# A change to a kernel

A Trainium2 kernel in raw Bass. Each change is traced through the code before it is run; then its result is given, and at the end why.

## The inputs

From the reference program:

~~~python
D_MODEL = 1024
BATCH = 1
SEQ = 1024
DEPTH = 2
N_MEM = 256
HEAD_DIM = 64
N_DIL_HEADS = 12
DIL_WIDTH = N_DIL_HEADS * HEAD_DIM
DIL_PATTERNS = ((128, 1), (512, 4), (2048, 16))
BLOCK = 128
N_SGU_GROUPS = 12
SGU_GROUP_DIM = 64
SGU_WIDTH = N_SGU_GROUPS * SGU_GROUP_DIM
CHUNK = 128
N_MEM_HEADS = 4
MEM_WIDTH = N_MEM_HEADS * HEAD_DIM
MIX_WIDTH = DIL_WIDTH + MEM_WIDTH
D_FF = ((-(-8 * D_MODEL // 3) + 255) // 256) * 256
DN_ALPHA = (2 * DEPTH) ** 0.25
DN_BETA = (8 * DEPTH) ** -0.25
N_A = (DEPTH + 1) // 2
N_B = DEPTH // 2
IN_A = 3 * DIL_WIDTH + MEM_WIDTH
IN_B = 2 * SGU_WIDTH + MEM_WIDTH
LN_EPS = 1e-5
kernel_name = "hybrid_dilated_gmlp_memory_deepnorm"
_drawn_inputs = setup_inputs
def setup_inputs(seed: int = 0) -> dict:
    key = jax.random.key(seed)
    ks = jax.random.split(key, 18)
    f32 = jnp.float32
    D = D_MODEL
    def nrm(k, shape, scale):
        return jax.random.normal(k, shape, f32) * scale
    return {
        "x": nrm(ks[0], (BATCH, SEQ, D), 1.0),
        "mem": nrm(ks[1], (BATCH, N_MEM, D), 1.0),
        "a_w_in": nrm(ks[2], (N_A, D, IN_A), D ** -0.5),
        "b_w_in": nrm(ks[3], (N_B, D, IN_B), D ** -0.5),
        "sgu_ln_g": 1.0 + nrm(ks[4], (N_B, SGU_WIDTH), 0.02),
        "sgu_ln_b": nrm(ks[5], (N_B, SGU_WIDTH), 0.02),
        "sgu_w_s": nrm(ks[6], (N_B, N_SGU_GROUPS, CHUNK, CHUNK), CHUNK ** -0.5),
        "sgu_b_s": 1.0 + nrm(ks[7], (N_B, N_SGU_GROUPS, CHUNK), 0.02),
        "w_mem_kv": nrm(ks[8], (DEPTH, D, 2 * MEM_WIDTH), D ** -0.5),
        "w_out": nrm(ks[9], (DEPTH, MIX_WIDTH, D), DN_BETA * MIX_WIDTH ** -0.5),
        "ln_mix_g": 1.0 + nrm(ks[10], (DEPTH, D), 0.02),
        "ln_mix_b": nrm(ks[11], (DEPTH, D), 0.02),
        "w_gate": nrm(ks[12], (DEPTH, D, D_FF), D ** -0.5),
        "w_up": nrm(ks[13], (DEPTH, D, D_FF), D ** -0.5),
        "w_down": nrm(ks[14], (DEPTH, D_FF, D), DN_BETA * D_FF ** -0.5),
        "ln_ffn_g": 1.0 + nrm(ks[15], (DEPTH, D), 0.02),
        "ln_ffn_b": nrm(ks[16], (DEPTH, D), 0.02),
    }
def setup_inputs(seed=0):
    import zlib
    import numpy as np
    out = dict(_drawn_inputs(seed))
    spreads = {}
    factors = {}
    for name, (base, spread) in spreads.items():
        noise = np.random.default_rng([zlib.crc32(name.encode()), seed]).standard_normal(out[name].shape)
        drawn = base * np.exp(spread * noise) if base else spread * noise
        out[name] = __import__('jax').numpy.asarray(drawn.astype(out[name].dtype))
    for name, factor in factors.items():
        out[name] = (out[name] * factor).astype(out[name].dtype)
    return out
~~~

## The kernel

This version passes the check below. Parts that the changes do not touch are left out, as marked.

~~~python
import numpy as np
import concourse.bass as bass
import concourse.mybir as mybir
F32 = mybir.dt.float32
F32R = mybir.dt.float32r
ALU = mybir.AluOpType
ACT = mybir.ActivationFunctionType
P = 128
S = 1024
D = 1024
M = 256
HD = 64
NT = S // P
KT = D // P
DIL_W = 768
MEM_W = 256
NDP = DIL_W // P
NMP = MEM_W // P
FF = 2816
NG = DIL_W // HD
NCH = FF // (2 * P)
# ... lines 22 to 27 left out
QSCALE = HD ** -0.5
U_MEM = (0, 98)
U_DIL = 6
U_V, U_U = 104, 110
U_OUT = (24, 116)
U_FFN = (32, 124)
U_END = 190
KB = 1024
A_XTH, A_XTL, A_XR = 0, 32 * KB, 64 * KB
A_WH, A_WL, A_RAW = 96 * KB, 120 * KB, 144 * KB
A_MV, A_MO, A_X = 152 * KB, 176 * KB, 184 * KB
A_SMALL = 206 * KB
def tables():
# ... lines 41 to 45 left out
    bias = np.where(count > 0, np.log(np.maximum(count, 1)) - slopes[:, None, None].astype(np.float64) * d, -1e30)
    return bias.astype(np.float32), np.eye(P, dtype=np.float32)
def build(nc, a, out):
    base = -(-nc.sbuf_base // 64) * 64
    def at(name, shape, dt, off):
        return nc.alloc_sbuf_tensor_at(name, shape, dt, offset=base + off)
    sems = {}
    def sem(name):
        if name not in sems:
            sems[name] = nc.alloc_semaphore(name)
        return sems[name]
    XTh = at("XTh", [P, KT, S], F32R, A_XTH)
    XTl = at("XTl", [P, KT, S], F32R, A_XTL)
    XR = at("XR", [P, NT, D], F32, A_XR)
# ... lines 60 to 68 left out
    memTh = at("memTh", [P, KT, M], F32R, A_MV)
    memTl = at("memTl", [P, KT, M], F32R, A_MV + 8 * KB)
    memraw = at("memraw", [P, 2, D], F32, A_MV + 16 * KB)
    class MemBuf:
# ... lines 73 to 80 left out
        zero = at("mzero", [P, M], F32, A_X + 18 * KB)
    class DilBuf:
        Qh = at("dQh", [P, 2, S], F32R, A_XR)
        Ql = at("dQl", [P, 2, S], F32R, A_XR + 8 * KB)
        Vh = at("dVh", [P, NT, 192], F32R, A_XR + 16 * KB)
        Vl = at("dVl", [P, NT, 192], F32R, A_XR + 22 * KB)
        RB = at("dRB", [P, 2, 2, HD], F32, A_XR + 28 * KB)
        RSb = at("dRS", [P, 2 * P], F32, A_XR + 29 * KB)
        Pb = at("dP", [P, 3, S], F32, A_X)
# ... lines 90 to 95 stand in the diff
    hid = at("hid", [P, 2, 512], F32, A_MO + 4 * KB)
    V = at("V", [P, NT, DIL_W], F32, A_MV)
    WSh = at("WSh", [P, NG, P], F32R, A_X)
    WSl = at("WSl", [P, NG, P], F32R, A_X + 6 * KB)
    wsraw = at("wsraw", [P, NG, P], F32, A_X + 12 * KB)
    sgb = at("sgb", [P, 2, DIL_W], F32, A_X + 12 * KB)
    VSh = at("VSh", [P, 2, NT, HD], F32R, A_X + 12 * KB)
    VSl = at("VSl", [P, 2, NT, HD], F32R, A_X + 16 * KB)
    ub = at("ub", [P, 2, M], F32, A_X + 20 * KB)
    small_at = [A_SMALL]
    def small(name, shape):
        n = 4 * int(np.prod(shape[1:]))
        t = at(name, shape, F32, small_at[0])
        small_at[0] += -(-n // 32) * 32
        return t
    ident = small("ident", [P, P])
    mneg = small("mneg", [P, 16])
    den = small("den", [P, 16])
    rden = small("rden", [P, 16])
    st = small("st", [P, NT, 3, 6])
    mv = small("mv", [P, NT, 2])
# ... lines 117 to 122 stand in the diff
    ps = nc.alloc_psum_tensor("ps", [P, 8 * 512], F32)
    def bank(b, n=512, off=0):
        return ps[:, 512 * b + off:512 * b + off + n]
    def cols(w, c0):
        return w[:, bass.ds(c0, P)].rearrange("(k p) c -> p k c", p=P)
    def load(sp, u, src):
        if not (isinstance(u, int) and u < RS):
            sp.wait_ge(split_done, u - RS + 1)
# ... lines 131 to 135 left out
        sp.dma_start(dst, src).then_inc(raw_landed[slot], 16)
    load.turn = 0
    split_done = sem("split_done")
    raw_landed = [sem(f"raw_landed{i}") for i in range(RS)]
    def used(u, c=None):
        for L in range(2):
# ... lines 142 to 159 left out
            return sem("vproj_product"), NT * ((u - U_V) // 2 + 1)
        return sem("uproj_product"), NT * ((u - U_U) // 2 + 1)
    def slot_of(u):
        if u < U_OUT[0]:
            return u % 3
        if u < U_MEM[1]:
            return u % WS
        return [2, 3, 4, 0, 1, 2][u - U_MEM[1]] if u < U_V else (u - U_V) % WS
    def user_before(u):
        return max((v for v in range(u) if slot_of(v) == slot_of(u)), default=None)
    def split(pool, u, before=None, turn=None, rounds=None, slot=None):
        if slot is None:
            slot = slot_of(u)
            before = user_before(u) if before is None else before
        turn = u % RS if turn is None else turn
        pool.wait_ge(raw_landed[turn], 16 * (u // RS + 1) if rounds is None else 16 * rounds)
        if before is not None:
            pool.wait_ge(*(before if isinstance(before, tuple) else used(before)))
        nc.gpsimd.tensor_tensor(Wh[:, slot, :], raw[:, turn, :], zcol[:, 0:1].to_broadcast([P, UNIT]),
                                ALU.add).then_inc(high_done, 1)
        pool.wait_ge(high_done, u + 1)
        nc.gpsimd.tensor_tensor(Wl[:, slot, :], raw[:, turn, :], Wh[:, slot, :].bitcast(F32),
                                ALU.subtract).then_inc(split_done, 1)
# ... lines 183 to 189 left out
    def rows_in(dst, slot, xh, xl, lo, n):
        for k in range(KT):
            wh, wl = wtile(slot, k)
            mm = three(dst, wh, wl, xh[:, k, lo:lo + n], xl[:, k, lo:lo + n], k == 0, k == KT - 1)
# ... lines 194 to 197 left out
        return M if kind == "mem" else P * (tile_of(n)[0] + 1)
# ... lines 199 to 209 left out
    def blocks(kind, it, i):
        s, lo, nk, _, last = it
        return nk - 1 if kind == "dil" and last and i == 0 else nk
    def pair_names(kind):
        def g(name, value=None):
            s = sem(f"{kind}_{name}")
            return s if value is None else (s, value)
# ... lines 217 to 226 left out
    def qk_pe(pe, kind, j, u, slots):
# ... lines 228 to 230 left out
        if what == "k" and kind == "mem":
            mm = rows_in(bank(b, M), slots[un], memTh, memTl, 0, M)
        else:
            mm = rows_in(bank(b), slots[un], XTh, XTl, h * 512, 512)
        mm.then_inc(sem(f"{kind}_qk_proj"), 1)
    def qk_act(act, kind, pi, j):
# ... lines 237 to 240 left out
        if what == "q":
            for hd in range(2):
                r = slice(HD * hd, HD * hd + HD)
                nc.scalar.activation(bf.Qh[r, hd, h * 512:h * 512 + 512], bank(b)[r, :], ACT.Copy,
                                     scale=QSCALE).then_inc(g("q_high"), 1)
# ... lines 246 to 265 left out
    def pair_pe(pe, kind, pi, u, slots, fill):
# ... lines 267 to 272 left out
        def scores(n):
# ... lines 274 to 278 left out
            for i in range(1 if w <= 512 else 2):
                dst = bank(2 * (n % 2) + i, nb)
                ks = slice(i * nb, (i + 1) * nb)
                q0 = slice(qt * P, (qt + 1) * P)
                mm = three(dst, bf.Qh[:, hd, q0], bf.Ql[:, hd, q0], Kh[:, ks], Kl[:, ks], True, True)
            mm.then_inc(g("scores"), 1)
        def turn(i, ab):
            s, lo, nk, first, last = its[i]
# ... lines 287 to 290 left out
            for k in range(blocks(kind, its[i], ab)):
                mm = nc.tensor.transpose(bank(4 + ab, P, k * P),
                                         bf.Pb[:, (2 * s + ab) % 3, (lo + k) * P:(lo + k + 1) * P], ident[:, :])
            mm.then_inc(g("turned"), 1)
        def pv(i):
            s, lo, nk, first, last = its[i]
# ... lines 297 to 305 left out
            for k in range(nk):
                mm = three(dst, bf.Vh[:, lo + k, HD * hd:HD * hd + P], bf.Vl[:, lo + k, HD * hd:HD * hd + P],
# ... lines 308 to 310 left out
            if hd == 1 and last:
                pe.wait_ge(*g("rden_wide", pi * 4 + c + 1))
                for q in range(2):
                    mm = nc.tensor.transpose(bank(6 + c % 2, P, 256 + q * P),
                                             bf.RB[:, q, :, :].rearrange("p a d -> p (a d)"), ident[:, :])
                mm.then_inc(g("rden_turned"), 1)
        def values(h):
            if h == 0:
                pe.wait_ge(split_done, u + 3)
            if kind == "mem":
                mm = rows_in(bank(4, M), slots[2], memTh, memTl, 0, M)
            else:
                mm = rows_in(bank(4 + h), slots[2], XTh, XTl, h * 512, 512)
# ... lines 324 to 333 left out
        for t in range(Kn // P):
            mm = nc.tensor.transpose(bank(6 + t // 4, P, (t % 4) * P), bf.vT[:, t * P:(t + 1) * P], ident[:, :])
            if t % 4 == 3 or t == Kn // P - 1:
                mm.then_inc(g("v_turned"), 1)
        for i, (s, lo, nk, first, last) in enumerate(its):
# ... lines 339 to 353 left out
    def pair_act(act, kind, pi, fill, beside=lambda i: None):
# ... lines 355 to 394 left out
        for i, (s, lo, nk, first, last) in enumerate(its):
# ... lines 396 to 411 left out
    def pair_dve(dve, kind, pi, dst, fill, beside=lambda i: None):
# ... lines 413 to 425 left out
        def logits(n):
# ... lines 427 to 433 left out
            if kind == "dil":
                if n == 0 or n == 2:
                    dve.wait_ge(*g(f"bias_landed{hd}", (pi + 1) * 16))
                bias = bf.B[:, hd, S - P - qt * P:S - P - qt * P + w]
            else:
                bias = bf.zero[:, :]
            nc.vector.memset(tick[:, n:n + 1], 0.0)
            o = bf.Pb[:, n % 3, 0:w]
            if w > 512:
                bias = bias.rearrange("p (a c) -> p a c", a=2)
# ... lines 444 to 446 left out
        def pt_low(i, ab):
            dve.wait_ge(*g("pt_high", pi * 2 * NI + 2 * i + ab + 1))
            k = blocks(kind, its[i], ab)
            nc.vector.tensor_tensor(PTl[:, i % 2, 0:k, ab, :], bank(4 + ab, k * P).rearrange("p (k q) -> p k q", q=P),
                                    PTh[:, i % 2, 0:k, ab, :].bitcast(F32), ALU.subtract).then_inc(g("pt_low"), 1)
# ... lines 452 to 466 left out
        def mix(c):
            dve.wait_ge(*g("rden_copied", pi * 4 + c + 1))
            nc.vector.tensor_tensor(dst(pi, c), bank(6 + c % 2, 256), bf.RSb[:, :], ALU.mult).then_inc(g("mixed"), 1)
# ... lines 470 to 473 left out
        for i, (s, lo, nk, first, last) in enumerate(its):
# ... lines 475 to 494 left out
    def mem_dst(pi, c):
# ... lines 496 to 498 left out
    def turn_pe(pe, g, t, src, nk=KT, bb=0):
        if t >= 2:
            pe.wait_ge(*g("xt_low", t - 1))
        b = bb + 2 * (t % 2)
        for k in range(nk):
            mm = nc.tensor.transpose(bank(b + k // 4, P, (k % 4) * P), src[:, k * P:(k + 1) * P], ident[:, :])
        mm.then_inc(g("xt_turned"), 1)
# ... lines 506 to 508 left out
    def turn_act(act, g, t, nk=KT, bb=0, high=XTh):
        act.wait_ge(*g("xt_turned", t + 1))
        nc.scalar.activation(high[:, 0:nk, t * P:(t + 1) * P], turned(t, nk, bb), ACT.Copy).then_inc(g("xt_high"), 1)
    def turn_dve(dve, g, t, nk=KT, bb=0, high=XTh, low=XTl):
        dve.wait_ge(*g("xt_high", t + 1))
        nc.vector.tensor_tensor(low[:, 0:nk, t * P:(t + 1) * P], turned(t, nk, bb),
                                high[:, 0:nk, t * P:(t + 1) * P].bitcast(F32), ALU.subtract).then_inc(g("xt_low"), 1)
    def acc_pe(pe, g, c, u, lhs, slots, ready, after=None):
        pe.wait_ge(split_done, u + 2)
        for t in range(NT):
            ready(t)
            for h in range(2):
                n = 2 * t + h
                if not (isinstance(c, int) and c * 16 + n < 4):
                    pe.wait_ge(*g("added", c * 16 + n - 3 + g.credit))
                for k in range(2):
                    lh, ll = lhs(k, t)
                    mm = three(bank(4 + n % 4), lh, ll, Wh[:, slots[k], h * 512:(h + 1) * 512],
                               Wl[:, slots[k], h * 512:(h + 1) * 512], k == 0, k == 1)
                mm.then_inc(g("product"), 1)
            if after:
                after(t)
    def acc_dve(dve, g, c, t, scaled=None):
        for h in range(2):
            n = 2 * t + h
            dve.wait_ge(*g("product", c * 16 + n + 1))
            x = XR[:, t, h * 512:(h + 1) * 512]
            if scaled:
# ... lines 537 to 557 stand in the diff
                for h in range(2):
                    nc.vector.bn_stats(st[:, t, h, :], XR[:, t, h * 512:(h + 1) * 512]).then_inc(g("ln_self"), 1)
                nself += 2
                dve.wait_ge(*g("ln_self", nself))
                nc.vector.bn_aggr(mv[:, t, :], st[:, t, 0:2, :].rearrange("p a b -> p (a b)")).then_inc(g("stats"), 1)
            if 1 <= t <= NT:
                q = t - 1
                dve.wait_ge(*g("root", t))
                nc.vector.reciprocal(rstd[:, q:q + 1], rstd[:, q:q + 1]).then_inc(g("ln_self"), 1)
                nself += 1
# ... lines 568 to 578 stand in the diff
            if 1 <= t <= NT:
                q = t - 1
# ... lines 581 to 596 stand in the diff
            eng.dma_start(dst[:, i, :], w.rearrange("(a n) -> a n", a=1).to_broadcast([P, n])).then_inc(g("gb_landed"), 16)
    class Names:
        def __init__(self, phase, rises=(), layer=0, credit=0):
            self.phase, self.rises, self.layer, self.credit = phase, dict(rises), layer, credit
# ... lines 601 to 608 stand in the diff
    gi = Names("in")
    gm = [Names("memory", {"xt_turned": 2, "xt_high": 2, "xt_low": 2}, L) for L in range(2)]
    go = [Names("out", OUT, L) for L in range(2)]
    gf = [Names("ffn", FFN, L, 4) for L in range(2)]
    def ffn_slots(L):
        return [slot_of(U_FFN[L] + j) for j in range(6)]
    def ffn_pe(pe, L, c, first, last):
        g = gf[L]
# ... lines 617 to 626 stand in the diff
                    pe.wait_ge(split_done, u + 2 * m + 2)
# ... lines 628 to 640 stand in the diff
        act.wait_ge(*g("gated", c * 4 + i - 2 + 1 + 2))
        nc.scalar.activation(silu[:, i % 2, :], bank(2 * (i % 2)), ACT.Silu).then_inc(g("silu"), 1)
    def ffn_high(act, L, c, i):
        g = gf[L]
        h, m = i // 2, i % 2
        act.wait_ge(*g("gated", c * 4 + i + 1 + 2))
        nc.scalar.activation(hidh[:, m, h * 512:(h + 1) * 512], hid[:, i % 2, :], ACT.Copy).then_inc(g("hid_high"), 1)
    def ffn_gated(dve, L, c, i):
        g = gf[L]
        dve.wait_ge(*g("silu", c * 4 + i + 1))
        dve.wait_ge(*g("up", c * 4 + i + 1))
        dve.wait_ge(*g("hid_low", c * 4 + i - 2 + 1 + 2))
        nc.vector.tensor_tensor(hid[:, i % 2, :], silu[:, i % 2, :], bank(2 * (i % 2) + 1),
                                ALU.mult).then_inc(g("gated"), 1)
    def ffn_low(dve, L, c, i):
        g = gf[L]
        h, m = i // 2, i % 2
        dve.wait_ge(*g("hid_high", c * 4 + i + 1))
# ... lines 659 to 677 stand in the diff
        if t == 0:
            pe.wait_ge(split_done, u + 2 * j + 2)
        if n >= 4:
            pe.wait_ge(*g("gelu", n - 3))
        s0 = slot_of(u + 2 * j)
        dst = bank(n % 4, M).rearrange("p (a c) -> p a c", c=P)
        for k in range(KT):
            mm = three(dst, XTh[:, k, t * P:(t + 1) * P], XTl[:, k, t * P:(t + 1) * P],
                       Wh[:, s0:s0 + 2, k * P:(k + 1) * P], Wl[:, s0:s0 + 2, k * P:(k + 1) * P],
                       k == 0, k == KT - 1)
        mm.then_inc(g("product"), 1)
    def channels(n):
        return V[:, n % NT, (n // NT) * M:(n // NT + 1) * M]
    MIX_AT = {3: (0, 1, 2, 3), 4: (4, 5), 5: (6, 7), 6: (8, 9), 7: (10, 11)}
    def turn_ws(pe):
        pe.wait_ge(*gsg("lower", 1))
        for i in range(NG):
            mm = nc.tensor.transpose(bank(4 + i // 4, P, (i % 4) * P), wsraw[:, i, :], ident[:, :])
        mm.then_inc(gsg("ws_turned"), 1)
# ... lines 697 to 716 left out
    def sgu_turn(pe, t):
        pe.wait_ge(*gsg("gate", NG))
        pe.wait_ge(*gup("gated", 2 * NT + t + 1))
        turn_pe(pe, gup, t, V[:, t, :], DIL_W // P, 4)
    def sgu_act(act):
        act.wait_ge(sem("mem_mixed"), 8 * NMP + 1)
        act.dma_start(wsraw[:, :, :], a["sgu_w_s"][0].rearrange("g t s -> t g s")).then_inc(gsg("ws_landed"), 16)
        with nc.allow_non_contiguous_dma(reason="1536 biases, once"):
            act.dma_start(bst[:, :], a["sgu_b_s"][0].rearrange("g t -> t g")).then_inc(gsg("bs_landed"), 16)
        for n in range(3 * NT):
            act.wait_ge(*gvp("product", n + 1))
            nc.scalar.activation(channels(n), bank(n % 4, M), ACT.Gelu_apprx_tanh).then_inc(gvp("gelu"), 1)
            if n == 9:
                act.wait_ge(*gsg("ws_turned", 1))
                nc.scalar.activation(WSh[:, :, :], ps[:, 2048:2048 + NG * P].rearrange("p (g t) -> p g t", t=P),
                                     ACT.Copy).then_inc(gsg("ws_high"), 1)
                load_gb(act, gsg, a["sgu_ln_g"][0], a["sgu_ln_b"][0], sgb)
            if n >= 2 * NT and n % 4 == 3:
                t0 = n % NT - 3
                act.wait_ge(*gsg("stats", t0 + 4))
                nc.scalar.activation(rstd[:, t0:t0 + 4], mv[:, t0:t0 + 4, 1], ACT.Sqrt,
                                     bias=eps[:, 0:1]).then_inc(gsg("root"), 1)
        def gelu(n):
            act.wait_ge(*gup("product", n + 1))
            if n >= 2:
                act.wait_ge(*gup("gated", n - 1))
            nc.scalar.activation(ub[:, n % 2, :], bank(n % 4, M), ACT.Gelu_apprx_tanh).then_inc(gup("gelu"), 1)
        gelu(0)
        gelu(1)
        for n in sorted(MIX_AT):
            for i in MIX_AT[n]:
                if i == 0:
                    act.wait_ge(*gsg("shifted", NT))
# ... lines 750 to 756 left out
        def turn(t):
            ts = slice(t * P, (t + 1) * P)
            turn_act(act, gup, t, DIL_W // P, 4)
            nc.scalar.activation(XTh[:, 6:8, ts], MO[:, :, ts], ACT.Copy).then_inc(gup("mo_high"), 1)
# ... lines 761 to 766 left out
    def sgu_dve(dve):
        for n in range(3 * NT):
            j, t = n // NT, n % NT
            dve.wait_ge(*gvp("gelu", n + 1))
            nc.vector.bn_stats(st[:, t, j, :], channels(n)).then_inc(gsg("partial"), 1)
            if n == 10:
                dve.wait_ge(*gsg("ws_high", 1))
                nc.vector.tensor_tensor(WSl[:, :, :], ps[:, 2048:2048 + NG * P].rearrange("p (g t) -> p g t", t=P),
                                        WSh[:, :, :].bitcast(F32), ALU.subtract).then_inc(gsg("ws_low"), 1)
            if j == 2:
                dve.wait_ge(*gsg("partial", n + 1))
                nc.vector.bn_aggr(mv[:, t, :], st[:, t, :, :].rearrange("p a b -> p (a b)")).then_inc(gsg("stats"), 1)
                if t % 4 == 3:
# ... lines 780 to 784 left out
                    for q in range(t0, t0 + 4):
                        nc.vector.tensor_scalar(V[:, q, :], V[:, q, :], mv[:, q, 0:1], rstd[:, q:q + 1], ALU.subtract,
                                                ALU.mult).then_inc(gsg("normed"), 1)
                        dve.wait_ge(*gsg("normed", q + 1))
                        nc.vector.tensor_tensor(V[:, q, :], V[:, q, :], sgb[:, 0, :], ALU.mult).then_inc(gsg("gained"), 1)
        dve.wait_ge(*gsg("bs_landed", 16))
        def gate(i):
            dve.wait_ge(*gsg("spatial", i + 1))
            nc.vector.tensor_scalar(V[:, :, i * HD:(i + 1) * HD], bank(4 + i % 4).rearrange("p (t c) -> p t c", c=HD),
                                    bst[:, i:i + 1], None, ALU.add).then_inc(gsg("gate"), 1)
        def gated(n):
            dve.wait_ge(*gup("gelu", n + 1))
            dve.wait_ge(*gsg("gate", 4 * (n // NT) + 4))
            nc.vector.tensor_tensor(channels(n), channels(n), ub[:, n % 2, :], ALU.mult).then_inc(gup("gated"), 1)
        for n in sorted(MIX_AT):
            for i in MIX_AT[n]:
                dve.wait_ge(*gsg("v_high", i + 1))
                nc.vector.tensor_tensor(VSl[:, i % 2, :, :], V[:, :, i * HD:(i + 1) * HD],
                                        VSh[:, i % 2, :, :].bitcast(F32), ALU.subtract).then_inc(gsg("v_low"), 1)
# ... lines 804 to 809 left out
        def turn(t):
            ts = slice(t * P, (t + 1) * P)
            turn_dve(dve, gup, t, DIL_W // P, 4)
            dve.wait_ge(*gup("mo_high", t + 1))
            nc.vector.tensor_tensor(XTl[:, 6:8, ts], MO[:, :, ts], XTh[:, 6:8, ts].bitcast(F32),
                                    ALU.subtract).then_inc(gup("mo_low"), 1)
# ... lines 816 to 825 left out
    def sgu_pool(pool):
        for t in range(NT):
            pool.wait_ge(*gsg("gained", t + 1))
            nc.gpsimd.tensor_tensor(V[:, t, :], V[:, t, :], sgb[:, 1, :], ALU.add).then_inc(gsg("shifted"), 1)
# ... lines 830 to 834 left out
    def _(sp):
# ... lines 836 to 843 left out
        def out_units(L):
            for k in range(KT):
                if L == 0 and k == 4:
                    for i in range(4):
                        if i == 0:
                            sp.wait_ge(sem("dil_scores"), 16 * NDP)
                        if i == 2:
                            sp.wait_ge(sem("dil_mixed"), 4 * NDP + 1)
# ... lines 852 to 864 left out
        for p in range(NDP):
            for j in range(3):
                load(sp, U_DIL + 3 * p + j, cols(w[0], j * DIL_W + p * P))
                if j == 1:
                    for hd in range(2):
                        if p == 0:
                            sp.wait_ge(sem("mem_mixed"), 4 * NMP + 1)
                        else:
                            sp.wait_ge(sem("dil_logits"), 16 * (p - 1) + 14 + 2 * hd)
                        sp.dma_start(DilBuf.B[:, hd, :], a["c_bias"][2 * p + hd]
# ... lines 875 to 877 left out
        mem_units(1)
        for j in range(6):
            load(sp, U_V + j, cols(w[1], DIL_W + j * P))
        for j in range(6):
            load(sp, U_U + j, cols(w[1], j * P))
# ... lines 883 to 889 stand in the diff
    def _(pool):
        nc.gpsimd.memset(zcol[:, :], 0.0).then_inc(sem("zcol_set"), 1)
        pool.wait_ge(sem("zcol_set"), 1)
        attention_over = (sem("dil_mixed"), 4 * NDP + 1)
        for u in range(U_FFN[0]):
            split(pool, u, attention_over if U_OUT[0] + 3 <= u < U_OUT[0] + 6 else None)
# ... lines 896 to 904 stand in the diff
                          U_FFN[L] // 2 + c * 3 + j // 2 + 1, slot_of(U_FFN[L] + j))
# ... lines 906 to 921 stand in the diff
        for t in range(NT):
            if t % 2 == 0:
                pe.wait_ge(sem(f"x_landed{t // 2}"), 16)
            turn_pe(pe, gi, t, XR[:, t, :])
        for t in range(2):
            pe.wait_ge(*gi("xt_low", NT - 1 + t))
            pe.wait_ge(sem("mem_landed0"), 16)
            turn_pe(pe, gm[0], t, memraw[:, t, :])
        for L in range(2):
            def slots(p):
                return [slot_of(U_MEM[L] + 3 * p + j) for j in range(3)]
            def mem_qk(p):
                return fills(lambda j: qk_pe(pe, "mem", j, U_MEM[L] + 3 * p, slots(p)), "mem")
            def dil_qk(p):
                return fills(lambda j: qk_pe(pe, "dil", j, U_DIL + p * 3, DILSL), "dil")
            if L == 0:
                pe.wait_ge(*gi("xt_low", NT))
                pe.wait_ge(*gm[0]("xt_low", 2))
                for f in mem_qk(0):
# ... lines 941 to 959 stand in the diff
                        mem_qk(p + 1) if p < NMP - 1 else dil_qk(0) if L == 0 else [])
            if L == 0:
                with pe.Fori(0, NDP - 1) as p:
                    pair_pe(pe, "dil", p, p * 3 + U_DIL, DILSL, dil_qk(p + 1))
                pair_pe(pe, "dil", NDP - 1, U_DIL + 3 * (NDP - 1), DILSL, [])
                pe.wait_ge(sem("dil_mixed"), 4 * NDP + 1)
            else:
                pe.wait_ge(sem("mem_mixed"), 8 * NMP + 1)
                sgu_pe(pe)
                pe.wait_ge(*gup("xt_low", NT))
            for c in range(KT // 2):
                def ready(t):
                    if L == 0 and t == 0:
                        pe.wait_ge(sem("mix_low"), max(MIX_ORDER.index(2 * c), MIX_ORDER.index(2 * c + 1)) + 1)
                    if L == 1 and c == 0:
                        pe.wait_ge(*gup("mo_low", t + 1))
# ... lines 976 to 982 stand in the diff
            ffn_pe(pe, L, NCH - 1, False, True)
    @block.scalar
    def _(act):
        for i in range(4):
            act.dma_start(XR[:, 2 * i:2 * i + 2, :], a["x"][0, 256 * i:256 * i + 256, :].rearrange("(t p) d -> p t d", p=P)
                          ).then_inc(sem(f"x_landed{i}"), 16)
            if i == 0:
                act.dma_start(ident[:, :], a["c_ident"]).then_inc(sem("const_landed"), 16)
        mem = a["mem"][0].rearrange("(t p) d -> p t d", p=P)
        act.dma_start(memraw[:, :, :], mem).then_inc(sem("mem_landed0"), 16)
# ... lines 993 to 996 left out
        for L in range(2):
            def mem_qk(p):
                return fills(lambda j: qk_act(act, "mem", NMP * L + p, j), "mem")
            def dil_qk(p):
                return fills(lambda j: qk_act(act, "dil", p, j), "dil")
# ... lines 1002 to 1006 left out
            if L == 0:
                with act.Fori(0, NDP - 1) as p:
                    pair_act(act, "dil", p, dil_qk(p + 1))
                def mix_high(i):
# ... lines 1011 to 1013 left out
                    if i == KT - 1:
                        act.wait_ge(sem("dil_mixed"), 4 * NDP + 1)
                    j = MIX_ORDER[i]
                    src = mixT[:, j, :] if j < NDP else MO[:, j - NDP, :]
                    nc.scalar.activation(XTh[:, j, :], src, ACT.Copy).then_inc(sem("mix_high"), 1)
                pair_act(act, "dil", NDP - 1, [], lambda i: mix_high(i - 2) if 0 <= i - 2 < KT - 1 else None)
                mix_high(KT - 1)
# ... lines 1021 to 1048 stand in the diff
            for q in (bf.Qh, bf.Ql):
                nc.vector.memset(q[HD:P, 0, :].bitcast(F32), 0.0).then_inc(g("cleared"), 1)
                nc.vector.memset(q[0:HD, 1, :].bitcast(F32), 0.0).then_inc(g("cleared"), 1)
            for v in (bf.Vh, bf.Vl):
                nc.vector.memset(v[:, :, HD:2 * HD].bitcast(F32), 0.0).then_inc(g("cleared"), 1)
# ... lines 1054 to 1059 left out
        def memory_start(L):
            g = pair_names("mem")
            nc.vector.memset(MemBuf.zero[:, :], 0.0).then_inc(g("zeroed"), 1)
            dve.wait_ge(*g("zeroed", L + 1))
            attention_start(g, MemBuf, L + 1)
        for t in range(2):
            turn_dve(dve, gm[0], t, high=memTh, low=memTl)
        dve.wait_ge(*gm[0]("xt_low", 2))
        memory_start(0)
        for L in range(2):
            def mem_qk(p):
                return fills(lambda j: qk_dve(dve, "mem", NMP * L + p, j), "mem")
            def dil_qk(p):
                return fills(lambda j: qk_dve(dve, "dil", p, j), "dil")
            if L == 0:
                attention_start(pair_names("dil"), DilBuf)
# ... lines 1076 to 1082 stand in the diff
                def mix_low(i):
                    j = MIX_ORDER[i]
                    src = mixT[:, j, :] if j < NDP else MO[:, j - NDP, :]
                    dve.wait_ge(sem("mix_high"), i + 1)
                    nc.vector.tensor_tensor(XTl[:, j, :], src, XTh[:, j, :].bitcast(F32),
                                            ALU.subtract).then_inc(sem("mix_low"), 1)
                pair_dve(dve, "dil", NDP - 1, dil_dst, [], lambda i: mix_low(i - 2) if 0 <= i - 2 < KT - 1 else None)
                mix_low(KT - 1)
            else:
                sgu_dve(dve)
            for c in range(KT // 2 - 1):
                for t in range(NT):
                    if L == 0 and c == 0 and t % 2 == 0:
                        dve.wait_ge(sem(f"x_again{t // 2}"), 16)
                    acc_dve(dve, go[L], c, t, ALPHA if c == 0 else None)
            if L == 0:
# ... lines 1099 to 1107 stand in the diff
                    ffn_gated(dve, L, c, i)
                    ffn_low(dve, L, c, i)
                for t in range(NT):
                    acc_dve(dve, gf[L], c, t)
# ... lines 1112 to 1130 stand in the diff
def kernel(**inputs):
    import concourse.bacc as bacc
    from concourse.bass_utils import run_bass_kernel_spmd
    nc = bacc.Bacc("TRN2", target_bir_lowering=False, num_devices=1)
    arrays = {n: np.ascontiguousarray(inputs[n]) for n in _INS}
# ... lines 1136 to 1142 left out
~~~

## The check

Each version is built for the chip and then run in the instruction-level simulator with its race detector on. The run must end, and the outputs must be finite and agree with the reference within bounds. A version can fail by a data race, a semaphore race, a deadlock, NaN or inf, wrong values, a read of memory that it has not written, or a refusal by the build. The simulator fills memory that was never written with NaN and refuses most reads of bytes that still belong to an earlier tile.

## Change 1, to the kernel above

~~~diff
--- before.py
+++ after.py
@@ -90,6 +90,8 @@
         B = at("dB", [P, 2, S], F32, A_X + 12 * KB)
         vT = at("dvT", [P, S], F32, A_X + 8 * KB)
     gb = at("gb", [P, 2, D], F32, A_X)
+    gb_mem = at("gb_mem", [P, 2, D], F32, A_MO)
+    fbuf = at("fbuf", [P, 2, 512], F32, A_X + 8 * KB)
     hidh = at("hidh", [P, 2, S], F32R, A_MV)
     hidl = at("hidl", [P, 2, S], F32R, A_MV + 8 * KB)
     silu = at("silu", [P, 2, 512], F32, A_MO)
@@ -117,6 +119,7 @@
     rstd = small("rstd", [P, NT])
     nmr = small("nmr", [P, NT])
     bst = small("bst", [P, NG])
+    gcol = small("gcol", [P, 2, KT])
     eps = small("eps", [P, 1])
     zcol = small("zcol", [P, 1])
     tick = small("tick", [P, 16])
@@ -537,21 +540,50 @@
                 nc.vector.scalar_tensor_tensor(x, x, scaled, bank(4 + n % 4), ALU.mult, ALU.add).then_inc(g("added"), 1)
             else:
                 nc.vector.tensor_tensor(x, x, bank(4 + n % 4), ALU.add).then_inc(g("added"), 1)
-    SKEW = 3
-    def norm_pe_after(pe, g):
+    def row_turn(pe, g, j, c):
+        h, k = j // KT, j % KT
+        if k == 0:
+            pe.wait_ge(*g("normed", 4 * h + 4))
+        if j == KT:
+            pe.wait_ge(*g("added", c * 16 + 16 + g.credit))
+        if k >= 4:
+            pe.wait_ge(*g("affine", j - 3))
+        for i in range(4):
+            mm = nc.tensor.transpose(bank(4 * h + k % 4, P, i * P), XR[:, 4 * h + i, k * P:(k + 1) * P], ident[:, :])
+        mm.then_inc(g("row_turned"), 1)
+    TURN_AFTER = {5: (0, 1, 2), 6: (3, 4, 5), 7: (6, 7)}
+    def norm_pe_after(pe, g, c):
         def after(t):
-            if SKEW <= t < SKEW + 4:
-                pe.wait_ge(*g("shifted", t - SKEW + 1))
-                turn_pe(pe, g, t - SKEW, XR[:, t - SKEW, :])
+            for j in TURN_AFTER.get(t, ()):
+                row_turn(pe, g, j, c)
         return after
-    def late_turn(pe, g, q, c):
-        if q == 4:
-            pe.wait_ge(*g("added", c * 16 + 16 + g.credit))
-        pe.wait_ge(*g("shifted", q + 1))
-        turn_pe(pe, g, q, XR[:, q, :], bb=4)
-    def norm_dve(dve, g, c, last, beside=lambda q: None):
+    def xt_unit(x, j):
+        return x[:, j % KT, 512 * (j // KT):512 * (j // KT) + 512]
+    def row_act(act, g, j):
+        act.wait_ge(*g("row_turned", j + 1))
+        if j == 0:
+            act.wait_ge(*g("col_landed", 32))
+        if j >= 2:
+            act.wait_ge(*g("xt_low", j - 1))
+        k = j % KT
+        nc.scalar.activation(fbuf[:, j % 2, :], bank(4 * (j // KT) + k % 4), ACT.Identity, bias=gcol[:, 1, k:k + 1],
+                             scale=gcol[:, 0, k:k + 1]).then_inc(g("affine"), 1)
+        act.wait_ge(*g("affine", j + 1))
+        nc.scalar.activation(xt_unit(XTh, j), fbuf[:, j % 2, :], ACT.Copy).then_inc(g("xt_high"), 1)
+    def row_dve(dve, g, j):
+        dve.wait_ge(*g("xt_high", j + 1))
+        nc.vector.tensor_tensor(xt_unit(XTl, j), fbuf[:, j % 2, :], xt_unit(XTh, j).bitcast(F32),
+                                ALU.subtract).then_inc(g("xt_low"), 1)
+    DVE_GAIN, DVE_SHIFT = (7,), (1, 3, 5, 6, 7)
+    def shifted(g, t):
+        if g is gf[1] and t in DVE_SHIFT:
+            return sem("final_dve"), DVE_SHIFT.index(t) + 1
+        n = t if g is not gf[1] else sum(q not in DVE_SHIFT for q in range(t))
+        return g("shifted", n + 1)
+    UNITS_AT = {6: (0, 1), 7: (2, 3), 8: (4, 5, 6, 7)}
+    def norm_dve(dve, g, c, last):
         nself = 0
-        for t in range(NT + SKEW):
+        for t in range(NT + (3 if last else 1)):
             if t < NT:
                 acc_dve(dve, g, c, t)
                 dve.wait_ge(*g("added", c * 16 + 2 * t + 2 + g.credit))
@@ -568,11 +600,21 @@
                 dve.wait_ge(*g("ln_self", nself))
                 nc.vector.tensor_scalar(nmr[:, q:q + 1], mv[:, q, 0:1], rstd[:, q:q + 1], -1.0, ALU.mult,
                                         ALU.mult).then_inc(g("rstd"), 1)
-            if t >= SKEW and not last:
-                turn_dve(dve, g, t - SKEW, bb=4 * (t - SKEW >= 4))
-                beside(t - SKEW)
-    def norm_act(act, g, last, beside=lambda q: None):
-        for t in range(NT + SKEW):
+            if not last:
+                for j in UNITS_AT.get(t, ()):
+                    row_dve(dve, g, j)
+                continue
+            q = t - 3
+            if q in DVE_GAIN:
+                dve.wait_ge(*g("normed", q + 1))
+                nc.vector.tensor_tensor(XR[:, q, :], XR[:, q, :], gb[:, 0, :], ALU.mult).then_inc(sem("final_gain"), 1)
+                dve.wait_ge(sem("final_gain"), DVE_GAIN.index(q) + 1)
+            elif q in DVE_SHIFT:
+                dve.wait_ge(*g("gained", q + 1))
+            if q in DVE_SHIFT:
+                nc.vector.tensor_tensor(XR[:, q, :], XR[:, q, :], gb[:, 1, :], ALU.add).then_inc(sem("final_dve"), 1)
+    def norm_act(act, g, last):
+        for t in range(NT + 1):
             if t < NT:
                 act.wait_ge(*g("stats", t + 1))
                 nc.scalar.activation(rstd[:, t:t + 1], mv[:, t, 1:2], ACT.Sqrt, bias=eps[:, 0:1]).then_inc(g("root"), 1)
@@ -581,16 +623,28 @@
                 act.wait_ge(*g("rstd", t))
                 nc.scalar.activation(XR[:, q, :], XR[:, q, :], ACT.Identity, bias=nmr[:, q:q + 1],
                                      scale=rstd[:, q:q + 1]).then_inc(g("normed"), 1)
-            if t >= SKEW and not last:
-                turn_act(act, g, t - SKEW, bb=4 * (t - SKEW >= 4))
-                beside(t - SKEW)
-    def norm_pool(pool, g):
+            if not last:
+                for j in UNITS_AT.get(t, ()):
+                    row_act(act, g, j)
+    def norm_pool(pool, g, tiles, last=False):
         pool.wait_ge(*g("gb_landed", 32))
-        for t in range(NT):
-            pool.wait_ge(*g("normed", t + 1))
-            nc.gpsimd.tensor_tensor(XR[:, t, :], XR[:, t, :], gb[:, 0, :], ALU.mult).then_inc(g("gained"), 1)
+        b = gb_mem if g is gf[0] else gb
+        for t in tiles:
+            if last:
+                pool.wait_ge(*g("normed", t + 1))
+                if t in DVE_GAIN:
+                    continue
+            elif t % 4 == 0:
+                pool.wait_ge(*g("row_turned", KT * (t // 4 + 1)))
+            nc.gpsimd.tensor_tensor(XR[:, t, :], XR[:, t, :], b[:, 0, :], ALU.mult).then_inc(g("gained"), 1)
+            if last and t in DVE_SHIFT:
+                continue
             pool.wait_ge(*g("gained", t + 1))
-            nc.gpsimd.tensor_tensor(XR[:, t, :], XR[:, t, :], gb[:, 1, :], ALU.add).then_inc(g("shifted"), 1)
+            nc.gpsimd.tensor_tensor(XR[:, t, :], XR[:, t, :], b[:, 1, :], ALU.add).then_inc(g("shifted"), 1)
+    def load_cols(eng, g, gain, shift):
+        with nc.allow_non_contiguous_dma(reason="1024 gains and shifts, once"):
+            for i, w in enumerate((gain, shift)):
+                eng.dma_start(gcol[:, i, :], w.rearrange("(k p) -> p k", p=P)).then_inc(g("col_landed"), 16)
     def load_gb(eng, g, gain, shift, dst):
         n = dst.shape[2]
         for i, w in enumerate((gain, shift)):
@@ -601,8 +655,9 @@
         def __call__(self, name, value=None):
             s = sem(f"{self.phase}_{name}")
             return s if value is None else (s, value + self.layer * self.rises.get(name, 0))
-    NORM = {"xt_turned": NT, "xt_high": NT, "xt_low": NT, "stats": NT, "root": NT, "rstd": NT, "normed": NT,
-            "gained": NT, "shifted": NT, "ln_self": 3 * NT, "gb_landed": 32}
+    NORM = {"row_turned": 2 * KT, "affine": 2 * KT, "xt_high": 2 * KT, "xt_low": 2 * KT, "stats": NT, "root": NT,
+            "rstd": NT, "normed": NT, "gained": NT, "shifted": NT, "ln_self": 3 * NT, "gb_landed": 32,
+            "col_landed": 32}
     OUT = {**NORM, "product": 16 * KT // 2, "added": 16 * KT // 2}
     FFN = {**NORM, "product": 16 * NCH, "added": 16 * NCH,
            **{x: 4 * NCH for x in ("gate", "up", "silu", "gated", "hid_high", "hid_low")}}
@@ -617,10 +672,10 @@
         sl = ffn_slots(L)
         u = U_FFN[L] + c * 6
         if first:
-            pe.wait_ge(*go[L]("xt_low", 4))
+            pe.wait_ge(*go[L]("xt_low", KT))
         for h in range(2):
             if first and h == 1:
-                pe.wait_ge(*go[L]("xt_low", NT))
+                pe.wait_ge(*go[L]("xt_low", 2 * KT))
             for m in range(2):
                 i = 2 * h + m
                 if h == 0:
@@ -628,13 +683,14 @@
                 pe.wait_ge(*g("gated", c * 4 + i - 2 + 1 + 2))
                 for j, name in enumerate(("gate", "up")):
                     rows_in(bank(2 * (i % 2) + j), sl[2 * m + j], XTh, XTl, h * 512, 512).then_inc(g(name), 1)
-                    if first and h == 0:
-                        late_turn(pe, go[L], 4 + 2 * m + j, KT // 2 - 1)
+                    if first and h == 0 and m == 0:
+                        for q in range(KT // 2):
+                            row_turn(pe, go[L], KT + 4 * j + q, KT // 2 - 1)
         def ready(t):
             if t % 4 == 0:
                 pe.wait_ge(*g("hid_low", c * 4 + 2 * (t // 4) + 2 + 2))
         acc_pe(pe, g, c, u + 4, lambda k, t: (hidh[:, k, t * P:(t + 1) * P], hidl[:, k, t * P:(t + 1) * P]),
-               sl[4:6], ready, after=norm_pe_after(pe, g) if last and L == 0 else None)
+               sl[4:6], ready, after=norm_pe_after(pe, g, c) if last and L == 0 else None)
     def ffn_silu(act, L, c, i):
         g = gf[L]
         act.wait_ge(*g("gate", c * 4 + i + 1))
@@ -659,19 +715,12 @@
         nc.vector.tensor_tensor(hidl[:, m, h * 512:(h + 1) * 512], hid[:, i % 2, :],
                                 hidh[:, m, h * 512:(h + 1) * 512].bitcast(F32),
                                 ALU.subtract).then_inc(g("hid_low"), 1)
-    def ffn_beside(one, two, L):
-        def beside(q):
-            if q == 5:
-                one(0)
-            elif q == 6:
-                two(0)
-            elif q == 7:
-                one(1)
-                two(1)
-                for i in (2, 3):
-                    one(i)
-                    two(i)
-        return beside
+    def ffn_first(row, one, two):
+        for j in range(KT, 2 * KT):
+            row(j)
+        for i in range(4):
+            one(i)
+            two(i)
     gvp, gup, gsg = Names("vproj"), Names("uproj"), Names("sgu")
     def wide_pe(pe, g, u, n):
         j, t = n // NT, n % NT
@@ -883,7 +932,7 @@
         out_units(1)
         ffn_units(1)
         for t in range(NT):
-            sp.wait_ge(*gf[1]("shifted", t + 1))
+            sp.wait_ge(*shifted(gf[1], t))
             sp.dma_start(out[0, t * P:(t + 1) * P, :], XR[:, t, :]).then_inc(sem("stored"), 16)
         sp.wait_ge(sem("stored"), 16 * NT)
     @block.gpsimd
@@ -896,9 +945,10 @@
         def ffn_units(L):
             for j in range(4):
                 split(pool, U_FFN[L] + j)
-            norm_pool(pool, go[L])
+            norm_pool(pool, go[L], range(4))
             for j in range(4, 6):
                 split(pool, U_FFN[L] + j)
+            norm_pool(pool, go[L], range(4, NT))
             with pool.Fori(1, NCH) as c:
                 for j in range(6):
                     split(pool, U_FFN[L] + c * 6 + j, used(U_FFN[L] + j, c - 1), (U_FFN[L] + j) % RS,
@@ -906,16 +956,18 @@
         ffn_units(0)
         for j in range(3):
             split(pool, U_MEM[1] + j)
-        norm_pool(pool, gf[0])
+        norm_pool(pool, gf[0], range(NT))
         for u in range(U_MEM[1] + 3, U_U):
             split(pool, u, (sem("mem_mixed"), 8 * NMP + 1) if U_V + 3 <= u < U_V + 6 else None)
             if u == U_V + 1:
                 sgu_start(pool)
+        for u in range(U_U, U_U + 4):
+            split(pool, u)
         sgu_pool(pool)
-        for u in range(U_U, U_FFN[1]):
+        for u in range(U_U + 4, U_FFN[1]):
             split(pool, u)
         ffn_units(1)
-        norm_pool(pool, gf[1])
+        norm_pool(pool, gf[1], range(NT), True)
     @block.tensor
     def _(pe):
         pe.wait_ge(sem("const_landed"), 16)
@@ -941,19 +993,18 @@
                     f()
             else:
                 for t in range(2):
-                    pe.wait_ge(*gf[0]("xt_low", 3 + t))
+                    pe.wait_ge(*gf[0]("xt_low", KT - 2 * (1 - t)))
                     if t == 0:
                         pe.wait_ge(sem("mem_landed1"), 16)
                     turn_pe(pe, gm[1], t, memraw[:, t, :])
                 k_, q0, q1 = mem_qk(0)
-                late_turn(pe, gf[0], 4, NCH - 1)
                 pe.wait_ge(*gm[1]("xt_low", 2))
                 k_()
-                late_turn(pe, gf[0], 5, NCH - 1)
-                q0()
-                late_turn(pe, gf[0], 6, NCH - 1)
-                late_turn(pe, gf[0], 7, NCH - 1)
-                pe.wait_ge(*gf[0]("xt_low", NT))
+                for j in range(KT, 2 * KT):
+                    row_turn(pe, gf[0], j, NCH - 1)
+                    if j == KT + 3:
+                        q0()
+                pe.wait_ge(*gf[0]("xt_low", 2 * KT))
                 q1()
             for p in range(NMP):
                 pair_pe(pe, "mem", NMP * L + p, U_MEM[L] + 3 * p, slots(p),
@@ -976,7 +1027,7 @@
                 u = U_OUT[L] + 2 * c
                 acc_pe(pe, go[L], c, u,
                        lambda k, t: (XTh[:, 2 * c + k, t * P:(t + 1) * P], XTl[:, 2 * c + k, t * P:(t + 1) * P]),
-                       [slot_of(u), slot_of(u + 1)], ready, after=norm_pe_after(pe, go[L]) if c == 3 else None)
+                       [slot_of(u), slot_of(u + 1)], ready, after=norm_pe_after(pe, go[L], c) if c == 3 else None)
             ffn_pe(pe, L, 0, True, False)
             with pe.Fori(1, NCH - 1) as c:
                 ffn_pe(pe, L, c, False, False)
@@ -1021,28 +1072,34 @@
                 load_gb(act, go[0], a["ln_mix_g"][0], a["ln_mix_b"][0], gb)
             else:
                 sgu_act(act)
-            norm_act(act, go[L], False, ffn_beside(lambda i: ffn_silu(act, L, 0, i), lambda i: ffn_high(act, L, 0, i), L))
+            load_cols(act, go[L], a["ln_mix_g"][L], a["ln_mix_b"][L])
+            norm_act(act, go[L], False)
+            ffn_first(lambda j: row_act(act, go[L], j), lambda i: ffn_silu(act, L, 0, i), lambda i: ffn_high(act, L, 0, i))
+            load_cols(act, gf[L], a["ln_ffn_g"][L], a["ln_ffn_b"][L]) if L == 0 else None
             act.wait_ge(*go[L]("shifted", NT))
-            load_gb(act, gf[L], a["ln_ffn_g"][L], a["ln_ffn_b"][L], gb)
             if L == 0:
                 act.wait_ge(sem("mix_low"), KT)
                 act.dma_start(memraw[:, :, :], mem).then_inc(sem("mem_landed1"), 16)
+            else:
+                load_gb(act, gf[1], a["ln_ffn_g"][1], a["ln_ffn_b"][1], gb)
             with act.Fori(1, NCH) as c:
                 for i in range(4):
                     ffn_silu(act, L, c, i)
                     ffn_high(act, L, c, i)
-            def beside(q):
+            if L == 0:
+                act.wait_ge(*gf[0]("hid_low", 4 * NCH + 2))
+                load_gb(act, gf[0], a["ln_ffn_g"][0], a["ln_ffn_b"][0], gb_mem)
+            norm_act(act, gf[L], L == 1)
+            if L == 0:
+                for t in range(2):
+                    turn_act(act, gm[1], t, high=memTh)
                 k_, q0, q1 = fills(lambda j: qk_act(act, "mem", NMP, j), "mem")
-                if q == 3:
-                    for t in range(2):
-                        turn_act(act, gm[1], t, high=memTh)
-                elif q == 5:
-                    k_()
-                elif q == 7:
-                    act.wait_ge(*gf[0]("shifted", NT))
-                    q0()
-                    q1()
-            norm_act(act, gf[L], L == 1, beside)
+                k_()
+                for j in range(KT, 2 * KT):
+                    row_act(act, gf[0], j)
+                act.wait_ge(*gf[0]("xt_low", 2 * KT))
+                q0()
+                q1()
     @block.vector
     def _(dve):
         def attention_start(g, bf, times=1):
@@ -1076,7 +1133,11 @@
                 for f in mem_qk(0):
                     f()
             for p in range(NMP):
-                pair_dve(dve, "mem", NMP * L + p, mem_dst, mem_qk(p + 1) if p < NMP - 1 else dil_qk(0) if L == 0 else [])
+                def beside(i):
+                    if L == 1 and p == 0 and i == 1:
+                        dve.wait_ge(*gf[0]("shifted", NT))
+                pair_dve(dve, "mem", NMP * L + p, mem_dst,
+                         mem_qk(p + 1) if p < NMP - 1 else dil_qk(0) if L == 0 else [], beside)
             if L == 0:
                 with dve.Fori(0, NDP - 1) as p:
                     pair_dve(dve, "dil", p, dil_dst, dil_qk(p + 1))
@@ -1099,9 +1160,10 @@
                 dve.sem_inc(gf[L]("gated"), 2)
                 dve.sem_inc(gf[L]("hid_low"), 2)
                 dve.sem_inc(gf[L]("added"), 4)
-            norm_dve(dve, go[L], KT // 2 - 1, False,
-                     ffn_beside(lambda i: ffn_gated(dve, L, 0, i), lambda i: ffn_low(dve, L, 0, i), L))
+            norm_dve(dve, go[L], KT // 2 - 1, False)
+            ffn_first(lambda j: row_dve(dve, go[L], j), lambda i: ffn_gated(dve, L, 0, i), lambda i: ffn_low(dve, L, 0, i))
             for t in range(NT):
+                dve.wait_ge(*go[L]("shifted", t + 1))
                 acc_dve(dve, gf[L], 0, t, ALPHA)
             with dve.Fori(1, NCH - 1) as c:
                 for i in range(4):
@@ -1112,19 +1174,18 @@
             for i in range(4):
                 ffn_gated(dve, L, NCH - 1, i)
                 ffn_low(dve, L, NCH - 1, i)
-            def beside(q):
+            norm_dve(dve, gf[L], NCH - 1, L == 1)
+            if L == 0:
+                for t in range(2):
+                    turn_dve(dve, gm[1], t, high=memTh, low=memTl)
                 k_, q0, q1 = fills(lambda j: qk_dve(dve, "mem", NMP, j), "mem")
-                if q == 3:
-                    for t in range(2):
-                        turn_dve(dve, gm[1], t, high=memTh, low=memTl)
-                elif q == 5:
-                    k_()
-                elif q == 7:
-                    dve.wait_ge(*gf[0]("shifted", NT))
-                    memory_start(1)
-                    q0()
-                    q1()
-            norm_dve(dve, gf[L], NCH - 1, L == 1, beside)
+                k_()
+                for j in range(KT, 2 * KT):
+                    row_dve(dve, gf[0], j)
+                dve.wait_ge(*gf[0]("xt_low", 2 * KT))
+                memory_start(1)
+                q0()
+                q1()
     block.__exit__(None, None, None)
 _INS = ["x", "mem", "a_w_in", "b_w_in", "sgu_ln_g", "sgu_ln_b", "sgu_w_s", "sgu_b_s", "w_mem_kv", "w_out",
         "ln_mix_g", "ln_mix_b", "w_gate", "w_up", "w_down", "ln_ffn_g", "ln_ffn_b"]
~~~

### Trace

**1. The hunks.**
- Buffers: `gb_mem` (8 KiB at A_MO, over `silu` and `hid`), `fbuf` (4 KiB at A_X+8K), `gcol` (64 bytes).
- PE: `row_turn` transposes one feature block of four token tiles, h=0 into banks 0-3 and h=1 into banks 4-7.
- ACT and DVE: `row_act` applies gain and shift per partition through `fbuf`, then writes `XTh`. `row_dve` writes `XTl`.
- `norm_dve` and `norm_act` are rebuilt around `UNITS_AT`. The final norm is divided between Pool and DVE (`final_gain`, `final_dve`).
- `norm_pool` takes tiles and waits on `row_turned`. `load_cols` and the `rises` entries are new.
- `ffn_pe` places units 8-15 at h=0, m=0. `ffn_first` replaces `ffn_beside`.
- SP stores wait on `shifted(...)`. Pool splits move around `norm_pool` and `sgu_pool`.
- PE, ACT and DVE at the layer boundary are reordered. DVE waits for `shifted` before the first FFN accumulation and in layer 1's first memory pair.

**2. Space and operands.** The printed small area is 512+64+64+64+576+64+32+32+64+64+32+32+64 = 1664 bytes, 64 more than before. From 206 KiB (210944) it ends at 212608 plus `base`, against about 212992. The value of `base` is not printed. The growth is one 64-byte unit, so a little risk remains. `fbuf` ends at A_X+12K, inside the region. ACT reads a PSUM bank with `[P,1]` bias and scale and writes fp32 to SBUF, which is legal. Pool touches SBUF only. `load_cols` moves single elements, 1024 per vector, under the non-contiguous permission.

**3. Can the overlapped turn deadlock inside the accumulation?** Take `go[L]`, c=3.
- After t=5, PE waits `normed` 4. ACT supplies it in its trip t=4, after `stats` 5 and `rstd` 4, which DVE gives after product t=4. Units 0,1,2 go to banks 0,1,2.
- After t=6, unit 3 goes out. Unit 4 waits `affine` 1 and unit 5 waits `affine` 2. ACT reaches units 0,1 in trip 6, needing `stats` 7 (product t=6, already issued) and `row_turned` 1 and 2.
- After t=7, units 6,7 wait `affine` 3,4. ACT does units 2,3 in trip 7 with `xt_low` 1 and 2, which DVE gave in its trip 6.
- Trip 8 handles units 4-7, and DVE follows with the same map.

No wait points forward.

**4. Are `fbuf` and the banks reused safely?** Unit j overwrites `fbuf[j%2]` after `xt_low` j-1, which means unit j-2 has been subtracted. The ACT copy came before that subtraction. ACT's own read after write has `act.wait_ge(*g("affine", j + 1))`. Unit j reuses the bank of unit j-4 after `affine` j-3. Unit 8 enters bank 4 after `added` c*16+16+credit: all accumulations have left banks 4-7.

**5. Does `XTh` change under the matmuls?** Accumulation c=3 reads blocks 6 and 7. Units 0-5 write only blocks 0-5. Units 6 and 7 are transposed after t=7, and the skill's TensorE page says matmuls complete in program order, so `row_turned` 7 covers those reads. In `ffn_pe`, h=0 reads columns 0:512 after `xt_low` 8; units 8-15 write 512:1024; h=1 waits `xt_low` 16. Gate i=0 reuses bank 0 only after `xt_low` 8, so ACT has finished it.

**6. Does Pool alter `XR` before the turn reads it?** Tiles 0-3 wait `row_turned` 8 and tiles 4-7 wait 16. In-order completion makes these cover every transpose of the half. `added` for FFN c=0 now follows `dve.wait_ge(*go[L]("shifted", t + 1))`. Pool's second half needs units 8-15, which PE issues in `ffn_pe` without needing splits U_FFN+4 or +5. Those splits wait for c=3 products, also earlier. No cycle.

**7. Column vectors.** Could a new `load_cols` overwrite `gcol` while ACT still reads it? Each `row_act` waits its own `affine`, so unit 15 is complete before ACT issues the next DMA. Each load gives 2×16 and the reader waits 32, plus 32 for layer 1. The rises agree: 16 for `row_turned`, `affine`, `xt_high` and `xt_low`.

**8. `gb_mem`.** The load waits `hid_low` 4*NCH+2, past the two credits, so the last read of `hid` and (in DVE order behind its waits) of `silu` is over. Pool reads it until `shifted` 8. The next writer there is the memory output `MO`. DVE waits `gf[0]("shifted", NT)` at i=1 of the first pair; a first `mix` needs both heads' last blocks. The position of `beside` in `pair_dve` and `mem_dst` are left out. ALPHA scaling of `XR` in `go[1]` also follows that wait.

**9. Layer boundary.** PE memory turn t=0 writes banks 0,1 after `xt_low` 6 (units 4,5 gone); t=1 writes banks 2,3 after 8. `memTh` overlays `hidh`, whose matmuls precede. Then `k_`, units 8-11, `q0`, units 12-15, `q1`. Unit 12 waits `affine` 9. ACT runs `k_()` then units 8-15, neither needing ACT's `q0`. DVE has the same order. In the old order late turns into banks 4-7 surrounded `k_` and `q0` with no wait for them, which places both below bank 4; their bank line is left out. Q writes and `memory_start(1)` follow `xt_low` 16, so `fbuf` is free. Where K lies is left out too; the old `k_` ran with `gb` live, which rules out only A_X to A_X+8K.

**10. Final norm.** Pool gains tiles 0-6, and DVE gains tile 7. Pool shifts 0,2,4: store waits are 1,2,3 plus NT. Tile 4 waits `gained` 5, five increments having been made. DVE shifts 1,3,5,6,7 after `gained` 2,4,6,7 or `final_gain` 1; `final_dve` then counts 1 to 5 in store order. DVE trips run to t=10, so q=7 is reached. `gb` was reloaded after `go[1]` `shifted` NT.

**11. SGU splits.** Units 110-113 take slots 0-3 and wait for V products 8, 8, 16, 16. Those depend on `gelu` and on the earlier `sgu_start`, not on `shifted`. `sgu_pool` then runs; U units 114,115 follow it. The spatial work needs only `shifted` and DVE/ACT, so PE is not held in a cycle by the printed lines.

**12. Arithmetic.** After the turn, features lie on partitions, so `scale=gcol[:,0,k]`, `bias=gcol[:,1,k]` gives gain times normed plus shift, and Pool applies the same to `XR`.

**13. Weighing.** No printed line yields a fault. The riskiest new access is Pool's read of `gb_mem` against the later writing of `MO`, closed by `dve.wait_ge(*gf[0]("shifted", NT))`. Left over are the unseen `MemBuf` and K placement and the tight small area. The forecast is that the version passes.

Verdict before the run: it passes the check (chance of passing: 83 in 100).

### Result

The version failed with a data race.

~~~text
PsumBankConflict: PSUM bank conflict (core 0): PE WRITE(ps) and the earlier Activation READ(ps) both use PSUM bank 0, partitions 0-31, and nothing orders them: the earlier instruction is Activation instruction #758 and engine PE is only synchronized with Activation instructions through #756.
Prior Instruction I-9153 : ACT Activation wait:S[vproj_product]>=21 out=[dt.float32@V_89_set+3584:[[6144, 128], [1, 256]]] in=[dt.float32@ps_set:[[4096, 128], [1, 256]], 0, 1, 0] func=ActivationFunctionType.Gelu_apprx_tanh  update:S[vproj_gelu]++1
Current Instruction I-5720 :  PE Matmult wait:S[split_done]>=112 out=[dt.float32@ps_set:[[4096, 128], [1, 256]]] in=[dt.float32r@Wh_52_set:[[6144, 128], [1024, 2], [1, 128]], dt.float32r@XTh_49_set:[[8192, 128], [1, 128]]] start_tensor_calc=True stop_tensor_calc=False tile_size=(128, 128) tile_position=(0, 0) 
~~~

## Trying a fix

PE's write waits `split_done` 112, so it is U product n=0 in `wide_pe`, into bank 0. The ACT read waits `vproj_product` 21, so it is V gelu n=20, from bank 20 % 4 = 0; PE is synchronized with Activation only through #756, not #758. In `wide_pe` the gelu wait starts at n=4 and counts only its own phase. Before the change, unit 111 was split after `sgu_pool`, whose waits on `gained` follow all V gelus. The new `for u in range(U_U, U_U + 4)` before `sgu_pool` removes that cover. Banks 1 to 3 have the same slip at n=1 to 3. PE itself must wait V gelu 21 to 24 there. A wait in `wide_pe` guards the banks and keeps the early splits.

~~~diff
--- before.py
+++ after.py
@@ -729,4 +729,6 @@
         if n >= 4:
             pe.wait_ge(*g("gelu", n - 3))
+        elif g is gup:
+            pe.wait_ge(*gvp("gelu", 3 * NT - 3 + n))
         s0 = slot_of(u + 2 * j)
         dst = bank(n % 4, M).rearrange("p (a c) -> p a c", c=P)
~~~

For n=0 to 3 the wait is 21 to 24, exactly the last V gelu in each of banks 0 to 3; later U products follow their own gelus. ACT issues the V gelus before any U gelu and needs no U product for them, so no cycle is visible. `sgu_pe` is left out, and it likely issues all V products first. The risk is a second fault later in layer 1 or in the divided final norm, where the printed waits and counts agree. Chance of passing: 86 in 100.

The patched version passed the check.

The pass confirms that waits for V gelus 21 to 24 close the race and uncover no second fault in the check; the patched version was not run on a chip. The patch cures the fault and keeps the early splits, giving up only the unsafe overlap. "PE itself must wait" is too strong: a Pool wait for `vproj_gelu` 24 before split 110 would serve too. The forecast's order inside the left-out `sgu_pe` is a guess.

## Why change 1 failed

The rule, in the message and on the Trainium skill's PSUM page, is that accesses by two engines to one bank and quadrant must be ordered. Before the change `split_done` carried that order from ACT through DVE and Pool to PE. By that page a real overlap on a chip raises `PSUM_COLLISION` and can corrupt the read.

The trace in hindsight. Step 11 missed the fault. It said that the V products for which the early splits wait "depend on `gelu` and on the earlier `sgu_start`, not on `shifted`", which holds, and tested only for a cycle. It never asked what order the moved `sgu_pool` had supplied to PE through `split_done`. The splits do sit behind early GELUs through PE's product chain, but a count of 16 V products cannot imply the GELUs n=20 to n=23.

The printed `if n >= 4` guard in `wide_pe`, `bank(n % 4, M)` in `sgu_act`, and `3 * NT` = 24 V products were enough to expose the unguarded start. A covering wait could still have stood in the left-out `sgu_pe`; the message shows that none ordered the pair. Step 4 checked bank reuse only for the new row turns. Step 13's "No printed line yields a fault" is therefore false, and its riskiest access, `gb_mem`, was the wrong place.

To carry over. When an instruction that signals a semaphore is moved ahead of other work on its engine, as the Pool splits were here, list what each consumer's wait on that semaphore used to imply through that work. Then check the first uses of every PSUM bank and buffer in the next phase, where a guard such as `n >= 4` is silent, for another wait that gives the same order.
